# A change to a kernel

A Trainium2 kernel in Tile for eight cores. Each change is traced through the code before it is run; then its result is given, and at the end why.

## The inputs

From the reference program:

~~~python
D_MODEL = 1024
BATCH = 1
SEQ = 1024
DEPTH = 1
N_META = 16
CHUNK = 128
META_PAD = (-N_META) % CHUNK
RET_HEADS = 8
RET_DK = 64
RET_DV = 128
RET_QK_W = RET_HEADS * RET_DK
RET_V_W = RET_HEADS * RET_DV
MLA_HEADS = 8
MLA_Q_RANK = 384
MLA_KV_RANK = 256
MLA_NOPE = 64
MLA_ROPE = 32
MLA_DV = 64
MLA_QK = MLA_NOPE + MLA_ROPE
D_FF = ((-(-8 * D_MODEL // 3) + 255) // 256) * 256
ROPE_BASE = 10000.0
RMS_EPS = 1e-6
GN_EPS = 1e-5
SPLIT_SIZES = (RET_QK_W, RET_QK_W, RET_V_W, RET_V_W, MLA_Q_RANK, MLA_KV_RANK, MLA_ROPE, D_MODEL, D_MODEL)
SPLIT_IDX = tuple(int(s) for s in np.cumsum(SPLIT_SIZES)[:-1])
D_IN = int(sum(SPLIT_SIZES))
kernel_name = "hybrid_retention_mla_gated_encoder"
_drawn_inputs = setup_float32
def setup_float32(seed: int = 0) -> dict:
    key = jax.random.key(0)
    ks = jax.random.split(key, 24)
    f32 = jnp.float32
    def nrm(k, shape, fan_in):
        return jax.random.normal(k, shape, f32) * (fan_in ** -0.5)
    def gain(k, shape):
        return 1.0 + 0.02 * jax.random.normal(k, shape, f32)
    h_idx = jnp.arange(RET_HEADS, dtype=f32)
    gamma = 1.0 - 2.0 ** (-5.0 - h_idx)
    decay_base = jnp.log(-jnp.log(gamma))
    return {
        'x': jax.random.normal(ks[0], (BATCH, SEQ, D_MODEL), f32),
        'meta_tokens': jax.random.normal(ks[1], (N_META, D_MODEL), f32),
        'norm_mix_w': gain(ks[2], (DEPTH, D_MODEL)),
        'w_in': nrm(ks[3], (DEPTH, D_MODEL, D_IN), D_MODEL),
        'ret_decay_fwd': decay_base[None] + 0.05 * jax.random.normal(ks[4], (DEPTH, RET_HEADS), f32),
        'ret_decay_bwd': decay_base[None] + 0.05 * jax.random.normal(ks[5], (DEPTH, RET_HEADS), f32),
        'ret_gn_w': gain(ks[6], (DEPTH, RET_V_W)),
        'w_ret_out': nrm(ks[7], (DEPTH, RET_V_W, D_MODEL), RET_V_W),
        'mla_q_norm_w': gain(ks[8], (DEPTH, MLA_Q_RANK)),
        'w_uq': nrm(ks[9], (DEPTH, MLA_Q_RANK, MLA_HEADS * MLA_QK), MLA_Q_RANK),
        'mla_kv_norm_w': gain(ks[10], (DEPTH, MLA_KV_RANK)),
        'w_uk': nrm(ks[11], (DEPTH, MLA_KV_RANK, MLA_HEADS * MLA_NOPE), MLA_KV_RANK),
        'w_uv': nrm(ks[12], (DEPTH, MLA_KV_RANK, MLA_HEADS * MLA_DV), MLA_KV_RANK),
        'w_mla_out': nrm(ks[13], (DEPTH, MLA_HEADS * MLA_DV, D_MODEL), MLA_HEADS * MLA_DV),
        'w_o': nrm(ks[14], (DEPTH, D_MODEL, D_MODEL), D_MODEL),
        'norm_ffn_w': gain(ks[15], (DEPTH, D_MODEL)),
        'w_ffn_gate': nrm(ks[16], (DEPTH, D_MODEL, D_FF), D_MODEL),
        'w_ffn_up': nrm(ks[17], (DEPTH, D_MODEL, D_FF), D_MODEL),
        'w_ffn_down': nrm(ks[18], (DEPTH, D_FF, D_MODEL), D_FF),
        'norm_final_w': gain(ks[19], (D_MODEL,)),
    }
def setup_float32(seed=0):
    import zlib
    import numpy as np
    out = dict(_drawn_inputs(seed))
    spreads = {}
    factors = {'norm_mix_w': 3.718,
     'ret_gn_w': 7.971,
     'mla_q_norm_w': 8.0,
     'mla_kv_norm_w': 8.0,
     'norm_ffn_w': 12.805,
     'norm_final_w': 8.057}
    for name, (base, spread) in spreads.items():
        noise = np.random.default_rng([zlib.crc32(name.encode()), seed]).standard_normal(out[name].shape)
        drawn = base * np.exp(spread * noise) if base else spread * noise
        out[name] = __import__('jax').numpy.asarray(drawn.astype(out[name].dtype))
    for name, factor in factors.items():
        out[name] = (out[name] * factor).astype(out[name].dtype)
    return out
def setup_inputs():
    return {k: jnp.asarray(v).astype(jnp.bfloat16) for k, v in setup_float32(0).items()}
~~~

## The kernel

This version passes the check below.

~~~python
from contextlib import ExitStack
import numpy as np
import concourse.bass as bass
from concourse import mybir
F32, BF, FP16 = mybir.dt.float32, mybir.dt.bfloat16, mybir.dt.float16
AF, OP, AX = mybir.ActivationFunctionType, mybir.AluOpType, mybir.AxisListType
GROUP = [list(range(8))]
T, D, FF, NM = 1024, 1024, 2816, 16
SC = 96.0 ** -0.5
def input_shard_spec():
    m = ("core_a", "core_b", "hbm")
    return {
        "x": (None, m, None),
        "w_uq": (None, None, m),
        "w_uk": (None, None, m),
        "w_uv": (None, None, m),
        "ret_decay_fwd": (None, m),
        "ret_decay_bwd": (None, m),
        "ret_gn_w": (None, m),
    }
def rope_table(dim):
    half = dim // 2
    inv = (10000.0 ** (-np.arange(half, dtype=np.float32) / half)).astype(np.float32)
    ang = np.arange(T + NM, dtype=np.float32)[:, None] * inv[None, :]
    c, s = np.cos(ang), np.sin(ang)
    return np.stack([c, c], 1), np.stack([-s, s], 1)
def constants():
    rc, rs = rope_table(64)
    mc, ms = rope_table(32)
    ret = np.concatenate([rc[:, 0], rs.reshape(-1, 64)], 1)
    mla = np.concatenate([mc.reshape(-1, 32), ms.reshape(-1, 32)], 1)
    p = np.arange(128)
    cols = np.stack([127 - p, p, p + 1, 128 - p, np.maximum(15 - p, 0), 0 * p, 0 * p, 0 * p], 1)
    dec = np.concatenate([p[None] - p[:, None], cols], 1)
    cs = (np.concatenate([mla[16:, 0:32].T, mla[16:, 32:64].T], 0) * SC).astype(np.float16)
    rot = ret[16:].reshape(8, 128, 96).transpose(1, 0, 2).reshape(128, 768)
    rot = np.concatenate([rot, dec], 1).astype(np.float16)
    return ret[:16].astype(np.float16), mla.astype(np.float32), cs, rot
def kernel(tc, ins, outs):
    nc = tc.nc
    E = mybir.EngineType
    with (
        tc.sbuf_pool(name="sb", bufs=1) as sb,
        tc.psum_pool(name="ps", bufs=1) as ps,
        tc.manual_schedule(engines={E.PE, E.Activation, E.DVE, E.Pool, E.SP}),
    ):
        body(tc, nc, sb, ps, ins, outs[0])
def body(tc, nc, sb, ps, ins, out):
    ret_np, mla_np, cs_np, rot_np = constants()
    c_ret = nc.inline_tensor(ret_np, name="c_ret")
    c_mla = nc.inline_tensor(mla_np, name="c_mla")
    c_cs = nc.inline_tensor(cs_np, name="c_cs")
    c_rot = nc.inline_tensor(rot_np, name="c_rot")
    c_id16 = nc.inline_tensor(np.eye(128, dtype=np.float16), name="c_id16")
    w_in = ins["w_in"][0].rearrange("(k p) n -> p k n", p=128)
    SYNC = mybir.DependencyInfo(mybir.DependencyClass.Sync, mybir.DependencyReason.DATA)
    flat = lambda ap: ap.rearrange("p t f -> p (t f)")
    v4 = lambda ap: ap.rearrange("p (b t) -> p b t", t=128)
    big = lambda name: ps.tile([128, 2, 512], F32, name=name, tag="big", bufs=2)
    mm = lambda name: ps.tile([128, 512], F32, name=name, tag="mm", bufs=4)
    tr = lambda name: ps.tile([128, 1024], FP16, name=name, tag="mm", bufs=4)
    half = lambda hf: slice(4 * hf, 4 * hf + 4)
    cols = lambda c: slice(512 * c, 512 * c + 512)
    opened, streams = [], []
    def exchange(shared, sems=1):
        if opened:
            opened.pop().__exit__(None, None, None)
        cm = tc.collective(replica_groups=GROUP, shared_outs=shared, sems=sems, stream=len(streams))
        streams.append(cm)
        cc = cm.__enter__()
        opened.append(cm)
        return cc
    bulk = []
    def load(dst, src, bound=True):
        d = nc.sync.dma_start(out=dst, in_=src)
        if len(bulk) >= 3 and bound:
            tc.add_manual_dep(d.ins, bulk[-3].name, SYNC, reason="bounded prefetch")
        bulk.append(d.ins)
        return d
    def behind(d, trig):
        tc.add_manual_dep(d.ins, trig.ins.name, SYNC, reason="behind the exchange")
        return d
    def small(dst, src, eng):
        return eng.dma_start(out=dst, in_=src, allow_slow_non_contiguous=True)
    vec = lambda v, k: v[0].rearrange("(k p) -> p k", p=128)
    x_meta = sb.tile([16, D], BF, name="x_meta", tag="sA")
    nc.gpsimd.dma_start(out=x_meta[:], in_=ins["meta_tokens"][:, :])
    x_own = sb.tile([128, D], BF, name="x_own")
    nc.sync.dma_start(out=x_own[:], in_=ins["x"][0])
    id16 = sb.tile([128, 128], FP16, name="id16")
    nc.scalar.dma_start(out=id16[:], in_=c_id16[:, :])
    nwr = sb.tile([16, 128], BF, name="nwr")
    for i, key in enumerate(("norm_mix_w", "norm_ffn_w")):
        nc.scalar.dma_start(out=nwr[8 * i:8 * i + 8, :], in_=ins[key][0].rearrange("(k p) -> k p", p=128))
    wh = sb.tile([128, 8, 384], BF, name="wh", tag="wh")
    wc = sb.tile([128, 8, 672], BF, name="wc", tag="W")
    for cs in (slice(384, 672), slice(0, 384)):
        for i in range(2):
            nc.sync.dma_start(out=wc[:, 4 * i:4 * i + 4, cs], in_=w_in[:, 4 * i:4 * i + 4, 3072 + cs.start:3072 + cs.stop])
    ucall = sb.tile([128, 8, D], FP16, name="ucall", tag="U")
    call = sb.tile([128, 8, 768], FP16, name="call", tag="C")
    oall = sb.tile([128, 8, 64], FP16, name="oall")
    yall = sb.tile([128, 8, 128], FP16, name="yall")
    cc0 = exchange([ucall[:], call[:], oall[:], yall[:]], sems=5)
    pid = nc.partition_id()
    mrot_own = sb.tile([128, 64], F32, name="mrot_own")
    small(mrot_own[:], c_mla[bass.ds(pid * 128 + 16, 128), :], nc.gpsimd)
    qkw = sb.tile([128, 6], BF, name="qkw")
    small(qkw[:, 0:3], ins["mla_q_norm_w"][0].rearrange("(p k) -> p k", k=3), nc.sync)
    small(qkw[:, 3:5], ins["mla_kv_norm_w"][0].rearrange("(p k) -> p k", k=2), nc.sync)
    small(qkw[:, 5:6], ins["ret_gn_w"][0].rearrange("(p o) -> p o", o=1), nc.sync)
    wuq = sb.tile([128, 3, 96], BF, name="wuq")
    nc.sync.dma_start(out=wuq[:], in_=ins["w_uq"][0].rearrange("(p k) n -> p k n", k=3))
    wukv = sb.tile([128, 2, 2, 64], BF, name="wukv")
    small(wukv[:, 0], ins["w_uk"][0].rearrange("(p k) n -> p k n", k=2), nc.sync)
    small(wukv[:, 1], ins["w_uv"][0].rearrange("(p k) n -> p k n", k=2), nc.sync)
    def head_weights(parts):
        for off, base, n in parts:
            d = nc.sync.dma_start(out=wh[:, :, off:off + n], in_=w_in[:, :, bass.ds(pid * n + base, n)])
        return d
    head_weights(((0, 0, 64), (64, 512, 64)))
    mrotm = sb.tile([16, 64], F32, name="mrotm")
    nc.sync.dma_start(out=mrotm[:], in_=c_mla[0:16, :])
    qcs = sb.tile([128, T], FP16, name="qcs")
    nc.sync.dma_start(out=qcs[64:128, :], in_=c_cs[:, :])
    nhalf = sb.tile([128, 8], F32, name="nhalf")
    nc.vector.memset(nhalf[:], -0.5)
    ones = sb.tile([128, 128], FP16, name="ones")
    nc.vector.memset(ones[:], 1.0)
    cnat = sb.tile([128, 768], FP16, name="cnat")
    nc.vector.memset(cnat[:, 640:704], 0.0)
    nc.vector.memset(qcs[0:64, :], SC)
    av = sb.tile([128, 9, 65], FP16, name="av")
    nc.vector.memset(av[:, :, 64:65], 1.0)
    ak2 = sb.tile([97, T + NM], FP16, name="ak2")
    nc.vector.memset(ak2[96:97, :], 1.0)
    st = sb.tile([128, 8, 128], F32, name="st", tag="gd")
    nc.vector.memset(st[64:128, 0, :], 0.0)
    cmn = sb.tile([16, 384], FP16, name="cmn")
    nc.vector.memset(cmn[:, 256:320], 0.0)
    def rstd(dst, ms, eps, n=1, p=128):
        tmp = sb.tile([128, 8], F32, name="rtmp", bufs=4)
        nc.vector.tensor_scalar(tmp[:p, :n], ms, 1.0, eps, op0=OP.mult, op1=OP.add)
        return nc.gpsimd.tensor_tensor(dst, tmp[:p, :n], nhalf[:p, :n], op=OP.pow)
    junk = lambda: sb.tile([128, D], BF, name="junk", bufs=1)
    junkv = lambda: sb.tile([128, 512], BF, name="junkv", bufs=1)
    warm = lambda n: [nc.tensor.matmul(pw[:, 0:128], ones[:], ones[:], start=True, stop=True) for _ in range(n)]
    pw = mm("warm")
    warm(34)
    sso = sb.tile([128, 4], F32, name="sso")
    nc.scalar.activation(junk()[:, 0:512], x_own[:, 0:512], AF.Square, scale=1.0 / 32, accum_out=sso[:, 0:1])
    nc.vector.scalar_tensor_tensor(junkv()[:], x_own[:, 512:1024], 1.0 / D, x_own[:, 512:1024], op0=OP.mult, op1=OP.mult, accum_out=sso[:, 1:2])
    nwf = sb.tile([128, 2, 8], F32, name="nwf")
    r_own = sb.tile([128, 2], F32, name="r_own")
    rt = sb.tile([128, 1], F32, name="rt")
    nc.vector.scalar_tensor_tensor(rt[:], sso[:, 0:1], 1e-6, sso[:, 1:2], op0=OP.add, op1=OP.add)
    nc.gpsimd.tensor_tensor(r_own[:, 0:1], rt[:], nhalf[:, 0:1], op=OP.pow)
    nc.tensor.matmul(pw[:, 256:272], nwr[:], id16[0:16, 0:16], start=True, stop=True)
    nc.vector.tensor_copy(nwf[:].rearrange("p a k -> p (a k)"), pw[:, 256:272])
    dg = sb.tile([128, 128], FP16, name="dg", bufs=2)
    nc.vector.tensor_scalar(dg[:], id16[:], r_own[:, 0:1], None, op0=OP.mult)
    uT = sb.tile([128, 8, 128], FP16, name="uT")
    pto = [mm("pt_own0"), mm("pt_own1")]
    for k in range(8):
        nc.tensor.matmul(pto[k // 4][:, 128 * (k % 4):128 * (k % 4) + 128], x_own[:, 128 * k:128 * k + 128], dg[:], start=True, stop=True)
    nc.vector.tensor_tensor(uT[:, 4:8, :], v4(pto[1][:]), nwf[:, 0, 4:8].unsqueeze(2).to_broadcast((128, 4, 128)), op=OP.mult)
    for k in range(4):
        nc.scalar.activation(uT[:, k, :], pto[0][:, 128 * k:128 * k + 128], AF.Copy, scale=nwf[:, 0, k:k + 1])
    nc.scalar.activation(junk()[0:16, :], x_meta[:], AF.Square, scale=1.0 / 32, accum_out=sso[0:16, 3:4])
    def rope(dst, src, cos, sin, shape, eng, dt=F32):
        p, n, h = shape
        a, b = (sb.tile([128, 4 if h == 32 else 1, 2, h], dt, name=f"rope_{i}{h}", bufs=3)[:p, :n] for i in "ab")
        eng.tensor_tensor(a, src, cos, op=OP.mult)
        for i in range(2):
            eng.tensor_tensor(b[:, :, i, :], src[:, :, 1 - i, :], sin[:, :, i, :], op=OP.mult)
        eng.tensor_tensor(dst, a, b, op=OP.add)
    h16 = lambda ap: ap.rearrange("p (n a h) -> p n a h", n=1, a=2)
    pck, pcq = mm("pck"), mm("pcq")
    for k in range(8):
        nc.tensor.matmul(pck[:, 0:288], uT[:, k, :], wc[:, k, 384:672], start=k == 0, stop=k == 7)
    for k in range(8):
        nc.tensor.matmul(pcq[:, 0:384], uT[:, k, :], wc[:, k, 0:384], start=k == 0, stop=k == 7)
    ss = sb.tile([128, 4], F32, name="ss_c")
    rc = sb.tile([128, 4], F32, name="r_c")
    qkwf = sb.tile([128, 6], F32, name="qkwf")
    pack = sb.tile([128, 768], FP16, name="pack")
    nc.scalar.activation(junk()[:, 0:256], pck[:, 0:256], AF.Square, scale=1.0 / 16, accum_out=ss[:, 1:2])
    rstd(rc[:, 1:2], ss[:, 1:2], 1e-6)
    rstd(r_own[0:16, 1:2], sso[0:16, 3:4], 1e-6, p=16)
    rope(h16(cnat[:, 704:736]), h16(pck[:, 256:288]), h16(mrot_own[:, 0:32]), h16(mrot_own[:, 32:64]), (128, 1, 16), nc.vector)
    nc.vector.tensor_copy(cnat[:, 736:768], cnat[:, 704:736])
    pmaj = lambda ap, k: ap.rearrange("p (j k) -> p j k", k=k)
    kmaj = lambda ap, k: ap.rearrange("p (k j) -> p j k", k=k)
    nc.vector.tensor_scalar(kmaj(cnat[:, 384:640], 2), pmaj(pck[:, 0:256], 2), rc[:, 1:2], None, op0=OP.mult)
    nc.scalar.activation(junk()[:, 0:384], pcq[:, 0:384], AF.Square, scale=384.0 ** -0.5, accum_out=ss[:, 0:1])
    ptk, ptq = tr("pt_ck"), tr("pt_cq")
    for j in (3, 4, 5):
        nc.tensor.transpose(ptk[:, 128 * (j % 3):128 * (j % 3) + 128], cnat[:, 128 * j:128 * j + 128], id16[:])
    nc.vector.tensor_copy(pack[:, 384:768], ptk[:, 0:384])
    inc = cc0.remote_dma_broadcast_einops(call[:, :, 384:768], pack[:, 384:768], remote_sem=cc0.sems[0], repeat="R p f -> S p R f")
    rstd(rc[:, 0:1], ss[:, 0:1], 1e-6)
    dgm = sb.tile([16, 16], FP16, name="dgm")
    nc.vector.tensor_scalar(dgm[:], id16[0:16, 0:16], r_own[0:16, 1:2], None, op0=OP.mult)
    uTm = sb.tile([128, 8, 16], FP16, name="uTm")
    pt = mm("pt_meta")
    for k in range(8):
        nc.tensor.matmul(pt[:, 16 * k:16 * k + 16], x_meta[:, 128 * k:128 * k + 128], dgm[:], start=True, stop=True)
    nc.vector.tensor_tensor(uTm[:], pt[:, 0:128].rearrange("p (k t) -> p k t", k=8), nwf[:, 0, :].unsqueeze(2).to_broadcast((128, 8, 16)), op=OP.mult)
    nc.vector.tensor_copy(qkwf[:], qkw[:])
    wuqs = sb.tile([128, 3, 128], FP16, name="wuqs")
    wukvs = sb.tile([128, 2, 128], FP16, name="wukvs")
    for i in range(2):
        nc.vector.tensor_tensor(wukvs[:, :, 64 * i:64 * i + 64], wukv[:, i], qkwf[:, 3:5].unsqueeze(2).to_broadcast((128, 2, 64)), op=OP.mult)
    nc.vector.tensor_tensor(wuqs[:, :, 0:96], wuq[:], qkwf[:, 0:3].unsqueeze(2).to_broadcast((128, 3, 96)), op=OP.mult)
    nc.vector.tensor_copy(wuqs[:, :, 96:112], wuqs[:, :, 80:96])
    nc.vector.tensor_copy(wuqs[:, :, 112:128], wuqs[:, :, 64:80])
    nc.scalar.activation(kmaj(cnat[:, 0:384], 3), pmaj(pcq[:, 0:384], 3), AF.Copy, scale=rc[:, 0:1])
    for j in range(3):
        nc.tensor.transpose(ptq[:, 128 * j:128 * j + 128], cnat[:, 128 * j:128 * j + 128], id16[:])
    packed = nc.vector.tensor_copy(pack[:, 0:384], ptq[:, 0:384])
    behind(head_weights(((128, 1024, 128),)), packed)
    incq = cc0.remote_dma_broadcast_einops(call[:, :, 0:384], pack[:, 0:384], remote_sem=cc0.sems[4], repeat="R p f -> S p R f")
    pcm = mm("pcm")
    for k in range(8):
        nc.tensor.matmul(pcm[0:16, 0:288], uTm[:, k, :], wc[:, k, 384:672], start=k == 0, stop=k == 7)
    nc.scalar.activation(junk()[0:16, 0:256], pcm[0:16, 0:256], AF.Square, scale=1.0 / 16, accum_out=ss[0:16, 2:3])
    rstd(rc[0:16, 2:3], ss[0:16, 2:3], 1e-6, p=16)
    inc0 = cc0.remote_dma_broadcast_einops(ucall[:], flat(uT[:]), remote_sem=cc0.sems[1], repeat="R p f -> S p R f")
    cc0.wait_inc(cc0.sems[0], inc, acquire=[call[:, :, 384:768]], expected_ns=3000)
    cc0.wait_inc(cc0.sems[4], incq, acquire=[call[:, :, 0:384]], expected_ns=5500)
    cc0.wait_inc(cc0.sems[1], inc0, acquire=[ucall[:]], expected_ns=11000)
    id32 = sb.tile([128, 128], F32, name="id32")
    first_w = nc.gpsimd.tensor_copy(id32[:], id16[:])
    behind(head_weights(((256, 2048, 128),)), first_w)
    crotm = sb.tile([16, 96], FP16, name="crotm")
    behind(nc.sync.dma_start(out=crotm[:], in_=c_ret[:, :]), first_w)
    dcy = sb.tile([128, 2], BF, name="dcy")
    for i, key in enumerate(("ret_decay_fwd", "ret_decay_bwd")):
        small(dcy[:, i:i + 1], ins[key][0:1, 0:1].to_broadcast((128, 1)), nc.sync)
    crd = sb.tile([128, 904], FP16, name="crd")
    nc.sync.dma_start(out=crd[:], in_=c_rot[:, :])
    crot = crd[:, 0:768].rearrange("p (t f) -> p t f", t=8)
    cdec = crd[:, 768:904]
    def ring(name, k, n, src, at=None, bound=True):
        at = sb.tile([128, 4096], BF, name=name, tag="ring", bufs=9) if at is None else at
        r = at[:, :k * n].rearrange("p (k n) -> p k n", k=k)
        for h in range(2):
            load(r[:, h * k // 2:(h + 1) * k // 2], src[:, h * k // 2:(h + 1) * k // 2], bound)
        return r
    wg = [ring(f"wg{i}", 8, 512, w_in[:, :, 3744 + 512 * i:4256 + 512 * i]) for i in range(4)]
    wro, wmo, wo = ([ring(f"{key}{i}", 4, D, ins[key][0].rearrange("(k p) n -> p k n", p=128)[:, 4 * i:4 * i + 4, :]) for i in range(n)]
                    for key, n in (("w_ret_out", 2), ("w_mla_out", 1), ("w_o", 2)))
    wf_bc = sb.tile([128, D], BF, name="wf_bc")
    load(wf_bc[:], ins["norm_final_w"].rearrange("(o d) -> o d", o=1).to_broadcast((128, D)))
    FCH = [(512 * i, min(512, FF - 512 * i)) for i in range(6)]
    w_gate = ins["w_ffn_gate"][0].rearrange("(k p) n -> p k n", p=128)
    w_up = ins["w_ffn_up"][0].rearrange("(k p) n -> p k n", p=128)
    w_down = ins["w_ffn_down"][0].rearrange("(k p) n -> p k n", p=128)
    prj = sb.tile([128, 9, 256], FP16, name="prj", tag="P")
    def meta_ret():
        pmm = mm("pmm")
        for k in range(8):
            nc.tensor.matmul(pmm[0:16, 0:256], uTm[:, k, :], wh[:, k, 0:256], start=k == 0, stop=k == 7)
        nc.scalar.copy(prj[0:16, 8, 0:256], pmm[0:16, 0:256])
    xTo = sb.tile([128, 2, 512], BF, name="xTo")
    def x_transposed():
        for a in range(2):
            ptx = mm("ptx")
            for b in range(4):
                k = 4 * a + b
                nc.tensor.matmul(ptx[:, 128 * b:128 * b + 128], x_own[:, 128 * k:128 * k + 128], id16[:], start=True, stop=True)
            nc.scalar.copy(xTo[:, a, :], ptx[:])
    sel = sb.tile([128, 96], FP16, name="sel")
    nc.gpsimd.tensor_copy(sel[:], id16[:, 0:96])
    nc.gpsimd.tensor_copy(sel[96:128, 64:96], id16[96:128, 96:128])
    idn = sb.tile([128, 128], FP16, name="idn")
    nc.gpsimd.tensor_scalar(idn[:], id16[:], -1.0, None, op0=OP.mult)
    gnh = sb.tile([128, 1], F32, name="gnh")
    nc.gpsimd.tensor_scalar(gnh[:], qkwf[:, 5:6], 0.5, None, op0=OP.mult)
    cmeta = sb.tile([128, 3, 16], FP16, name="cmeta")
    rgt = sb.tile([128, 8, 128], FP16, name="rgt", tag="rgt")
    sg = sb.tile([128, 8, 128], FP16, name="sg", tag="sg")
    qkr = sb.tile([128, 9, 128], FP16, name="qkr")
    qfb = sb.tile([128, 8, 128], FP16, name="qfb", tag="qfb")
    kfb = sb.tile([128, 9, 128], FP16, name="kfb", tag="kfb")
    ed = sb.tile([128, 4], F32, name="ed")
    dm = sb.tile([128, 128], F32, name="dm")
    mask = sb.tile([128, 128], F32, name="mask")
    wv = sb.tile([128, 8], F32, name="wv")
    wks = sb.tile([128, 8], F32, name="wks")
    r4 = lambda ap: ap.rearrange("p t (b h) -> p t b h", b=2)
    def rot(p, t0, n, c, tab, eng):
        ts, cs = slice(t0, t0 + n), slice(c, c + 64)
        rope(r4(qkr[:p, ts, cs]), r4(prj[:p, ts, cs]), tab[:, :, 0:32].unsqueeze(2).to_broadcast((p, n, 2, 32)), r4(tab[:, :, 32:96]), (p, n, 32), eng, FP16)
    def ret_proj(t):
        pm = mm("pm")
        for k in range(8):
            nc.tensor.matmul(pm[:, 0:256], ucall[:, t, 128 * k:128 * k + 128], wh[:, k, 0:256], start=k == 0, stop=k == 7)
        nc.scalar.copy(prj[:, t, :], pm[:, 0:256])
    phg = [None, None]
    def ret_g(hf):
        phg[hf] = mm("phg")
        for i in range(4):
            for k in range(8):
                nc.tensor.matmul(phg[hf][:, 128 * i:128 * i + 128], ucall[:, 4 * hf + i, 128 * k:128 * k + 128], wh[:, k, 256:384], start=k == 0, stop=k == 7)
        nc.scalar.activation(rgt[:, half(hf), :], v4(phg[hf][:]), AF.Tanh, scale=0.5)
    def decays_a():
        nc.scalar.activation(ed[:, 0:2], dcy[:], AF.Exp)
        nc.gpsimd.tensor_copy(ed[0:64, 2:3], ed[0:64, 0:1])
        nc.gpsimd.tensor_copy(ed[64:128, 2:3], ed[64:128, 1:2])
        for c, e in ((0, 0), (1, 1), (2, 0), (3, 1), (4, 0)):
            nc.gpsimd.tensor_scalar(wv[:, c:c + 1], cdec[:, 128 + c:129 + c], ed[:, e:e + 1], None, op0=OP.mult)
        nc.gpsimd.tensor_scalar(wv[:, 5:6], ed[:, 2:3], 128.0, None, op0=OP.mult)
        nc.vector.tensor_scalar(dm[:], cdec[:, 0:128], ed[:, 0:1], None, op0=OP.mult)
        nc.gpsimd.tensor_scalar(ed[:, 3:4], ed[:, 1:2], -1.0, None, op0=OP.mult)
        nc.vector.scalar_tensor_tensor(dm[:], cdec[:, 0:128], ed[:, 3:4], dm[:], op0=OP.mult, op1=OP.max)
    def decays_b():
        nc.scalar.activation(wv[:, 0:6], wv[:, 0:6], AF.Exp, scale=-1.0)
        nc.scalar.activation(mask[:], dm[:], AF.Exp, scale=-1.0)
        nc.gpsimd.tensor_scalar(wks[:, 0:5], wv[:, 0:5], 0.125, None, op0=OP.mult)
        rot(16, 8, 1, 64, crotm[:].unsqueeze(1), nc.gpsimd)
        nc.gpsimd.tensor_scalar(kfb[0:16, 8, 0:64], qkr[0:16, 8, 64:128], wks[0:16, 4:5], None, op0=OP.mult)
    def ret_rot(hf):
        hs = half(hf)
        rot(128, 4 * hf, 4, 64, crot[:, hs], nc.vector)
        for i in range(2):
            nc.vector.tensor_scalar(kfb[:, hs, 64 * i:64 * i + 64], qkr[:, hs, 64:128], wks[:, i:i + 1], None, op0=OP.mult)
        rot(128, 4 * hf, 4, 0, crot[:, hs], nc.gpsimd)
    def ret_q(hf):
        hs = half(hf)
        for i in range(2):
            nc.vector.tensor_scalar(qfb[:, hs, 64 * i:64 * i + 64], qkr[:, hs, 0:64], wv[:, 2 + i:3 + i], None, op0=OP.mult)
    def ret_sg(hf):
        hs = half(hf)
        nc.vector.scalar_tensor_tensor(sg[:, hs, :], rgt[:, hs, :], 1.0, v4(phg[hf][:]), op0=OP.add, op1=OP.mult)
    keys = call[:, :, 640:768]
    aq = sb.tile([128, T], FP16, name="aq")
    aq2 = sb.tile([97, T], FP16, name="aq2")
    mx = sb.tile([128, 8], F32, name="mx")
    mxm = sb.tile([128, 8], F32, name="mxm")
    nm = sb.tile([128, 8], FP16, name="nm")
    on = sb.tile([128, 8, 64], FP16, name="on")
    pTT = []
    rs_o = sb.tile([128, 8], F32, name="rs_o")
    def meta_c():
        nc.vector.tensor_scalar(kmaj(cmn[:, 0:256], 2), pmaj(pcm[0:16, 0:256], 2), rc[0:16, 2:3], None, op0=OP.mult)
        rope(h16(cmn[:, 320:352]), h16(pcm[0:16, 256:288]), h16(mrotm[:, 0:32]), h16(mrotm[:, 32:64]), (16, 1, 16), nc.vector)
        nc.vector.tensor_copy(cmn[:, 352:384], cmn[:, 320:352])
    def meta_t():
        pt = tr("pt_cm")
        for j in range(3):
            nc.tensor.transpose(pt[:, 16 * j:16 * j + 16], cmn[:, 128 * j:128 * j + 128], id16[0:16, 0:16])
        nc.vector.tensor_copy(flat(cmeta[:]), pt[:, 0:48])
    def mla_q(hf):
        pq = mm("pq")
        for k in range(3):
            nc.tensor.matmul(pq[:], wuqs[:, k, :], call[:, half(hf), 128 * k:128 * k + 128], start=k == 0, stop=k == 2)
        nc.vector.tensor_tensor(aq[:, cols(hf)], pq[:], qcs[:, cols(hf)], op=OP.mult)
    def mla_k(hf):
        pk = mm("pk")
        for k in range(2):
            nc.tensor.matmul(pk[0:64, :], wukvs[:, k, 0:64], call[:, half(hf), 384 + 128 * k:512 + 128 * k], start=k == 0, stop=k == 1)
        nc.scalar.copy(keys[0:64, half(hf), :], v4(pk[0:64, :]))
    def mla_km():
        pk = mm("pk")
        for k in range(2):
            nc.tensor.matmul(pk[0:64, 0:16], wukvs[:, k, 0:64], cmeta[:, k, :], start=k == 0, stop=k == 1)
        nc.scalar.copy(cmeta[0:64, 2, :], pk[0:64, 0:16])
        pv = mm("pvm")
        for k in range(2):
            nc.tensor.matmul(pv[0:16, 0:64], cmeta[:, k, :], wukvs[:, k, 64:128], start=k == 0, stop=k == 1)
        nc.scalar.copy(av[0:16, 8, 0:64], pv[0:16, 0:64])
    def mla_mm():
        psm = mm("psm")
        for t in range(8):
            nc.tensor.matmul(psm[:, 16 * t:16 * t + 16], aq[:, 128 * t:128 * t + 128], cmeta[:, 2, :], start=True, stop=True)
        nc.vector.reduce_max(out=mxm[:], in_=psm[:, 0:128].rearrange("p (t m) -> p t m", t=8), axis=AX.X)
    def mla_ak2():
        nc.gpsimd.tensor_copy(ak2[0:96, 0:T].rearrange("p (t f) -> p t f", t=8), keys[0:96])
        nc.gpsimd.tensor_copy(ak2[0:96, T:T + NM], cmeta[0:96, 2, :])
    def mla_max(t):
        pS = big("pS")
        for j in range(2):
            nc.tensor.matmul(pS[:, j, :], aq[:, 128 * t:128 * t + 128], keys[:, 4 * j:4 * j + 4, :], start=True, stop=True)
        nc.vector.reduce_max(out=mx[:, t:t + 1], in_=pS[:], axis=AX.XY)
        if t % 4 == 3:
            nc.vector.tensor_tensor(nm[:, half(t // 4)], mx[:, half(t // 4)], mxm[:, half(t // 4)], op=OP.max)
    def mla_sel(hf):
        p2 = mm("p2")
        nc.tensor.matmul(p2[0:96, :], sel[:], aq[:, cols(hf)], start=True, stop=True)
        nc.scalar.copy(aq2[0:96, cols(hf)], p2[0:96, :])
    def mla_row(hf):
        pr = mm("pr")
        for i in range(4):
            t = 4 * hf + i
            nc.tensor.matmul(pr[96:97, 128 * i:128 * i + 128], nm[:, t:t + 1], idn[:], start=True, stop=True)
        nc.vector.tensor_copy(aq2[96:97, cols(hf)], pr[96:97, :])
    def mla_exp(hf, j):
        if j == 0:
            pTT.append(sb.tile([128, 9, 512], FP16, name=f"pT{hf}", tag="W"))
        pS = big("pST")
        for a in range(2):
            kt = 2 * j + a
            nc.tensor.matmul(pS[:, a, :], ak2[0:97, 128 * kt:128 * kt + 128], aq2[:, cols(hf)], start=True, stop=True)
        nc.scalar.activation(pTT[hf][:, 2 * j:2 * j + 2, :], pS[:], AF.Exp)
    def mla_expm(hf):
        pS = mm("pSm")
        nc.tensor.matmul(pS[0:16, :], ak2[0:97, T:T + NM], aq2[:, cols(hf)], start=True, stop=True)
        nc.scalar.activation(pTT[hf][0:16, 8, :], pS[0:16, :], AF.Exp)
    def mla_v():
        pv = mm("pv")
        pvv = pv[:].rearrange("p (t f) -> p t f", t=8)
        for t in range(8):
            for k in range(2):
                nc.tensor.matmul(pvv[:, t, :], call[:, t, 384 + 128 * k:512 + 128 * k], wukvs[:, k, 64:128], start=k == 0, stop=k == 1)
        nc.scalar.copy(av[:, 0:8, 0:64], pvv)
    def mla_pv(hf):
        hs = half(hf)
        po = mm("po")
        pov = po[:, 0:260].rearrange("p (t f) -> p t f", t=4)
        for i in range(4):
            for kt in (8, 0, 1, 2, 3, 4, 5, 6, 7):
                kp = 128 if kt < 8 else 16
                nc.tensor.matmul(pov[:, i, :], pTT[hf][:kp, kt, 128 * i:128 * i + 128], av[:kp, kt, :], start=kt == 8, stop=kt == 7)
        nc.vector.reciprocal(rs_o[:, hs], pov[:, :, 64])
        nc.vector.tensor_tensor(on[:, hs, :], pov[:, :, 0:64], rs_o[:, hs].unsqueeze(2).to_broadcast((128, 4, 64)), op=OP.mult)
    def mla_send():
        inc = cc0.remote_dma_broadcast_einops(oall[:], on[:], remote_sem=cc0.sems[2], rearrange="R p S f -> S p R f")
        cc0.wait_inc(cc0.sems[2], inc, acquire=[oall[:]], expected_ns=2500)
    stb = sb.tile([128, 8, 128], BF, name="stb", tag="sA")
    qT = sb.tile([64, 8, 128], FP16, name="rqT", tag="rqT")
    kT = sb.tile([64, 8, 128], FP16, name="rkT", tag="rkT")
    qfbT = sb.tile([128, 8, 128], FP16, name="qfbT", tag="rqfbT")
    vb = prj[:, :, 128:256]
    smk = sb.tile([128, 8, 128], BF, name="smk")
    yT = sb.tile([128, 8, 128], FP16, name="yT", tag="rkT")
    ygn = sb.tile([128, 8, 128], FP16, name="ygn", tag="rgt")
    yg = sb.tile([128, 8, 128], FP16, name="yg", tag="qfb")
    mv = sb.tile([128, 8, 2], F32, name="mv")
    rs_y = sb.tile([128, 8], F32, name="rs_y")
    nb = sb.tile([128, 8], F32, name="nb")
    pys = [None, None]
    def ret_tr(i):
        src, dst, w = ((qkr[:, 0:8, 0:64], qT, 64), (qkr[:, 0:8, 64:128], kT, 64), (qfb, qfbT, 128))[i]
        pt = tr("pt_r") if i == 2 else ps.tile([128, 2048], FP16, name="pt_r", tag="big", bufs=2)[:, 0:1024]
        for t in range(8):
            nc.tensor.transpose(pt[0:w, 128 * t:128 * t + 128], src[:, t, :], id16[:])
        if i == 0:
            nc.scalar.activation(flat(dst[:]), pt[0:w, :], AF.Copy, scale=0.125)
        else:
            nc.scalar.copy(flat(dst[:]), pt[0:w, :])
    def ret_state():
        for a in range(2):
            pst = mm("pst")
            pv_ = v4(pst[:])
            for s in range(4 * a, 4 * a + 4):
                if s == 0:
                    nc.tensor.matmul(pv_[0:64, 0, :], kfb[0:16, 8, 0:64], prj[0:16, 8, 128:256], start=True, stop=True)
                    continue
                nc.tensor.matmul(pv_[0:64, s % 4, :], kfb[:, s - 1, 0:64], prj[:, s - 1, 128:256], start=True, stop=True)
                nc.tensor.matmul(pv_[64:128, s % 4, :], kfb[:, 8 - s, 64:128], prj[:, 8 - s, 128:256], start=True, stop=True)
            for s in range(4 * a, 4 * a + 4):
                if s == 0:
                    nc.vector.tensor_copy(st[0:64, 0, :], pv_[0:64, 0, :])
                else:
                    nc.vector.scalar_tensor_tensor(st[:, s, :], st[:, s - 1, :], wv[:, 5:6], pv_[:, s % 4, :], op0=OP.mult, op1=OP.add)
    def ret_stb():
        nc.gpsimd.tensor_copy(stb[0:64], st[0:64])
        nc.scalar.copy(stb[64:128], st[64:128, ::-1, :])
    def ret_score(hf):
        psS = mm("psS")
        for i in range(4):
            t = 4 * hf + i
            nc.tensor.matmul(psS[:, 128 * i:128 * i + 128], kT[:, t, :], qT[:, t, :], start=True, stop=True)
        nc.vector.tensor_tensor(smk[:, half(hf), :], v4(psS[:]), mask[:].unsqueeze(1).to_broadcast((128, 4, 128)), op=OP.mult)
    def ret_y(hf):
        py = pys[hf] = mm("py")
        for i in range(4):
            t = 4 * hf + i
            o = py[:, 128 * i:128 * i + 128]
            nc.tensor.matmul(o, smk[:, t, :], vb[:, t, :], start=True, stop=False)
            nc.tensor.matmul(o, qfbT[:, t, :], stb[:, t, :], start=False, stop=True)
        st6 = sb.tile([128, 4, 6], F32, name="st6", bufs=2)
        for i in range(4):
            t = 4 * hf + i
            nc.vector.bn_stats(st6[:, i, :], py[:, 128 * i:128 * i + 128])
        for i in range(4):
            nc.vector.bn_aggr(mv[:, 4 * hf + i, :], st6[:, i, :])
        rstd(rs_y[:, half(hf)], mv[:, half(hf), 1], 1e-5, n=4)
    def ret_norm(hf):
        hs = half(hf)
        if hf:
            for i in range(4):
                t = 4 * hf + i
                nc.vector.tensor_scalar(ygn[:, t, :], pys[hf][:, 128 * i:128 * i + 128], mv[:, t, 0:1], rs_y[:, t:t + 1], op0=OP.subtract, op1=OP.mult)
            return
        nc.vector.scalar_tensor_tensor(nb[:, hs], mv[:, hs, 0], -1.0, rs_y[:, hs], op0=OP.mult, op1=OP.mult)
        for i in range(4):
            t = 4 * hf + i
            nc.scalar.activation(ygn[:, t, :], pys[hf][:, 128 * i:128 * i + 128], AF.Identity, scale=rs_y[:, t:t + 1], bias=nb[:, t:t + 1])
    def ret_gate(hf):
        hs = half(hf)
        nc.vector.tensor_tensor(yg[:, hs, :], ygn[:, hs, :], sg[:, hs, :], op=OP.mult)
    def ret_send():
        pt = tr("pt_y")
        for t in range(8):
            nc.tensor.transpose(pt[:, 128 * t:128 * t + 128], yg[:, t, :], id16[:])
        nc.vector.tensor_scalar(flat(yT[:]), pt[:], gnh[:], None, op0=OP.mult)
        inc = cc0.remote_dma_broadcast_einops(yall[:], yT[:], remote_sem=cc0.sems[3], rearrange="R p S f -> S p R f")
        cc0.wait_inc(cc0.sems[3], inc, acquire=[yall[:]], expected_ns=2500)
    gt = sb.tile([128, 4, 512], FP16, name="gt")
    pgs = [None] * 4
    def gates(c, part=None):
        if part in (None, 0):
            pgs[c] = mm("pg")
        for b in range(4) if part is None else (2 * part, 2 * part + 1):
            for k in range(8):
                nc.tensor.matmul(pgs[c][:, 128 * b:128 * b + 128], wg[c][:, k, 128 * b:128 * b + 128], uT[:, k, :], start=k == 0, stop=k == 7)
        if part in (None, 1):
            nc.scalar.activation(gt[:, c, :], pgs[c][:], AF.Tanh, scale=0.5)
    def proj(dst, w, src, nk, b0, n):
        for k in range(nk):
            for b in range(n):
                cs = slice(128 * (b0 + b), 128 * (b0 + b) + 128)
                nc.tensor.matmul(dst[:, 128 * b:128 * b + 128], w[k // 4][:, k % 4, cs], src[:, k, :], start=k + b == 0, stop=k + b == nk + n - 2)
    mla_k(0)
    mla_k(1)
    meta_c()
    mla_q(0)
    mla_q(1)
    mla_max(0)
    x_transposed()
    mla_max(1)
    meta_t()
    mla_km()
    mla_max(2)
    mla_mm()
    mla_v()
    mla_max(3)
    mla_sel(0)
    mla_sel(1)
    mla_ak2()
    ret_proj(0)
    mla_row(0)
    mla_max(4)
    ret_proj(1)
    meta_ret()
    mla_exp(0, 0)
    mla_max(5)
    ret_proj(2)
    mla_exp(0, 1)
    mla_max(6)
    ret_proj(3)
    mla_exp(0, 2)
    mla_max(7)
    decays_a()
    ret_proj(4)
    mla_exp(0, 3)
    mla_expm(0)
    decays_b()
    ret_rot(0)
    mla_row(1)
    ret_proj(5)
    ret_proj(6)
    ret_q(0)
    ret_proj(7)
    spare = sb.tile([128, 2, 4096], BF, name="spareU", tag="U")
    spare = [spare[:, 0, :], spare[:, 1, :], sb.tile([128, 4096], BF, name="spareC", tag="C")[:]]
    wgu, wdn = [], []
    for c, (o, n) in enumerate(FCH):
        wgu.append([ring(f"w{a}{c}", 8, n, w[:, :, o:o + n], spare.pop(0) if spare else None) for a, w in (("gate", w_gate), ("up", w_up))])
    for o, n, kk in ((0, 384, 8), (384, 384, 8), (768, 256, 16)):
        for k0 in range(0, 22, kk):
            k1 = min(22, k0 + kk)
            wdn.append((o, n, k0, k1, ring(f"wdown{o}_{k0}", k1 - k0, n, w_down[:, k0:k1, o:o + n], bound=False)))
    ret_rot(1)
    mla_pv(0)
    ret_state()
    ret_tr(1)
    ret_tr(0)
    ret_stb()
    ret_q(1)
    mla_exp(1, 0)
    ret_g(0)
    ret_tr(2)
    ret_score(0)
    ret_score(1)
    ret_sg(0)
    ret_g(1)
    ret_y(0)
    ret_y(1)
    ret_sg(1)
    mla_exp(1, 1)
    gates(0)
    ret_norm(0)
    mla_exp(1, 2)
    ret_norm(1)
    gates(1)
    mla_exp(1, 3)
    mla_expm(1)
    ret_gate(0)
    ret_gate(1)
    ret_send()
    gates(2)
    mla_pv(1)
    mla_send()
    gates(3)
    oT = sb.tile([128, 4, 128], FP16, name="oT")
    mb = sb.tile([128, 8, 128], F32, name="mb", tag="gd")
    mT = sb.tile([128, 8, 128], BF, name="mT", tag="rqT")
    gtv = lambda i, b0, n: v4(flat(gt[:, 2 * i:2 * i + 2, :]))[:, b0:b0 + n, :]
    for b0, n in ((0, 4), (4, 4)):
        pyr = mm("pyr")
        proj(pyr, wro, yall, 8, b0, n)
        if b0 == 0:
            pt = tr("pt_o")
            for k in range(4):
                nc.tensor.transpose(pt[:, 128 * k:128 * k + 128], flat(oall[:, 2 * k:2 * k + 2, :]), id16[:])
            nc.scalar.copy(flat(oT[:]), pt[:, 0:512])
        nc.vector.scalar_tensor_tensor(mb[:, b0:b0 + n, :], gtv(0, b0, n), 1.0, v4(pyr[:, 0:128 * n]), op0=OP.add, op1=OP.mult)
    for b0, n in ((0, 2), (2, 3), (5, 3)):
        pym = mm("pym")
        proj(pym, wmo, oT, 4, b0, n)
        ma = sb.tile([128, 4, 128], F32, name="ma", tag="g1", bufs=2)[:, 0:n, :]
        nc.vector.scalar_tensor_tensor(ma, gtv(1, b0, n), 1.0, v4(pym[:, 0:128 * n]), op0=OP.add, op1=OP.mult)
        nc.vector.tensor_tensor(mT[:, b0:b0 + n, :], ma, mb[:, b0:b0 + n, :], op=OP.add)
    h2T = sb.tile([128, 8, 128], F32, name="h2T", tag="P")
    u2T = sb.tile([128, 8, 128], BF, name="u2T", tag="sA")
    sqT = sb.tile([128, 8, 128], BF, name="sqT", tag="sg")
    xTv = v4(flat(xTo[:]))
    for b0, n in ((0, 4), (4, 3), (7, 1)):
        ph = mm("ph")
        proj(ph, wo, mT, 8, b0, n)
        bs = slice(b0, b0 + n)
        nc.vector.scalar_tensor_tensor(h2T[:, bs, :], v4(ph[:, 0:128 * n]), 0.5, xTv[:, bs, :], op0=OP.mult, op1=OP.add)
        nc.vector.tensor_tensor(u2T[:, bs, :], h2T[:, bs, :], nwf[:, 1, bs].unsqueeze(2).to_broadcast((128, n, 128)), op=OP.mult)
        nc.scalar.activation(sqT[:, bs, :], h2T[:, bs, :], AF.Square)
    sq = sb.tile([128, 6], F32, name="sq")
    r2 = sb.tile([128, 2], F32, name="r2")
    r2b = sb.tile([128, 128], FP16, name="r2b")
    aT = sb.tile([128, 22, 128], BF, name="aT", tag="W")
    def ffn_half(c, a):
        n = FCH[c][1]
        pg = mm("pgu")
        for k in range(8):
            for b in range(n // 128):
                nc.tensor.matmul(pg[:, 128 * b:128 * b + 128], wgu[c][a][:, k, 128 * b:128 * b + 128], u2T[:, k, :], start=k + b == 0, stop=k + b == 6 + n // 128)
        return pg
    def factor_a():
        pss = big("pss")[:, 0, :]
        for b in range(8):
            nc.tensor.matmul(pss[:, 0:1], sqT[:, b, :], ones[:, 0:1], start=b == 0, stop=b == 7)
        nc.vector.tensor_scalar(sq[:, 5:6], pss[:, 0:1], 1.0 / D, None, op0=OP.mult)
        rstd(r2[:, 0:1], sq[:, 5:6], 1e-6)
        dg2 = sb.tile([128, 128], FP16, name="dg", bufs=2)
        nc.vector.tensor_scalar(dg2[:], id16[:], r2[:, 0:1], None, op0=OP.mult)
        return dg2
    def factor_b(dg2):
        prb = big("prb")[:, 0, :]
        nc.tensor.matmul(prb[:, 0:128], ones[:], dg2[:], start=True, stop=True)
        nc.vector.tensor_copy(r2b[:], prb[:, 0:128])
    h2 = sb.tile([128, D], F32, name="h2", tag="wh")
    def h2_natural():
        ptn = big("ptn")
        for b in range(8):
            nc.tensor.transpose(ptn[:, b // 4, 128 * (b % 4):128 * (b % 4) + 128], h2T[:, b, :], id32[:])
        nc.scalar.copy(h2[:].rearrange("p (a f) -> p a f", a=2), ptn[:])
    for c, (o, n) in enumerate(FCH):
        nb_ = n // 128
        pg = ffn_half(c, 0)
        if c == 0:
            dg2 = factor_a()
            h2_natural()
        pu = ffn_half(c, 1)
        if c == 0:
            factor_b(dg2)
            yfin = sb.tile([128, 8, D], BF, name="yfin", tag="U")
            rall = sb.tile([128, 8, 1], F32, name="rall")
            cc4 = exchange([yfin[:], rall[:]], sems=5)
        rb = r2b[:].unsqueeze(1).to_broadcast((128, nb_, 128))
        g1 = sb.tile([128, 512], F32, name="g1", bufs=2)
        nc.vector.tensor_tensor(v4(g1[:, 0:n]), v4(pg[:, 0:n]), rb, op=OP.mult)
        sl = sb.tile([128, 512], BF, name="sl", bufs=2)
        nc.scalar.activation(sl[:, 0:n], g1[:, 0:n], AF.Silu)
        sr = sb.tile([128, 512], BF, name="sr", bufs=2)
        nc.vector.tensor_tensor(v4(sr[:, 0:n]), v4(sl[:, 0:n]), rb, op=OP.mult)
        nc.vector.tensor_tensor(flat(aT[:, 4 * c:4 * c + nb_, :]), pu[:, 0:n], sr[:, 0:n], op=OP.mult)
    yo = sb.tile([128, D], BF, name="yo", tag="rqfbT")
    h3 = sb.tile([128, D], F32, name="h3", tag="gd")
    pd = [big("pd"), big("pd")]
    PIECES = ((0, 384, pd[0][:, 0, 0:384]), (384, 384, pd[1][:, 0, 0:384]), (768, 128, pd[0][:, 1, 0:128]), (896, 128, pd[1][:, 1, 0:128]))
    for q, (o, n, pq) in enumerate(PIECES):
        cs = slice(o, o + n)
        for wo_, wn, k0, k1, w in wdn:
            if wo_ <= o < wo_ + wn:
                for k in range(k0, k1):
                    nc.tensor.matmul(pq, aT[:, k, :], w[:, k - k0, o - wo_:o - wo_ + n], start=k == 0, stop=k == 21)
        nc.vector.tensor_tensor(h3[:, cs], pq, h2[:, cs], op=OP.add)
        nc.vector.tensor_tensor(yo[:, cs], h3[:, cs], wf_bc[:, cs], op=OP.mult)
        nc.scalar.activation(junk()[:, 0:n], h3[:, cs], AF.Square, scale=1.0 / 32, accum_out=sq[:, q:q + 1])
        if q == 2:
            nc.vector.reduce_sum(out=sq[:, 4:5], in_=sq[:, 0:3], axis=AX.X)
        inc = cc4.remote_dma_broadcast_einops(yfin[:, :, cs], yo[:, cs], remote_sem=cc4.sems[q], repeat="R p f -> S p R f")
    nc.vector.scalar_tensor_tensor(sq[:, 5:6], sq[:, 3:4], 1e-6, sq[:, 4:5], op0=OP.add, op1=OP.add)
    nc.gpsimd.tensor_tensor(r2[:, 1:2], sq[:, 5:6], nhalf[:, 0:1], op=OP.pow)
    inc2 = cc4.remote_dma_broadcast_einops(rall[:], r2[:, 1:2], remote_sem=cc4.sems[4], repeat="R p f -> S p R f")
    for q, (o, n, pq) in enumerate(PIECES):
        cc4.wait_inc(cc4.sems[q], inc, acquire=[yfin[:, :, o:o + n]], expected_ns=3000)
    cc4.wait_inc(cc4.sems[4], inc2, acquire=[rall[:]], expected_ns=2000)
    opened.pop().__exit__(None, None, None)
    out_t = out[0].rearrange("(r p) d -> p r d", p=128)
    nc.vector.tensor_scalar(yfin[:, 0, 0:512], yfin[:, 0, 0:512], rall[:, 0, 0:1], None, op0=OP.mult)
    nc.vector.tensor_scalar(yfin[:, 0, 512:1024], yfin[:, 0, 512:1024], rall[:, 0, 0:1], None, op0=OP.mult)
    for r in (1, 2, 4, 5, 3, 6, 7):
        if r in (3, 6):
            nc.scalar.activation(yfin[:, r, :], yfin[:, r, :], AF.Copy, scale=rall[:, r, 0:1])
        else:
            nc.vector.tensor_scalar(yfin[:, r, :], yfin[:, r, :], rall[:, r, 0:1], None, op0=OP.mult)
    nc.sync.dma_start(out=out_t[:, 0, 0:512], in_=yfin[:, 0, 0:512])
    nc.sync.dma_start(out=out_t[:, 0, 512:1024], in_=yfin[:, 0, 512:1024])
    for lo, hi in ((1, 3), (3, 6), (6, 8)):
        nc.sync.dma_start(out=out_t[:, lo:hi, :], in_=yfin[:, lo:hi, :])
~~~

## The check

Each version is built for the chip and then run in the instruction-level simulator with its race detector on. The run must end, and the outputs must be finite and agree with the reference within bounds. A version can fail by a data race, a semaphore race, a deadlock, NaN or inf, wrong values, a read of memory that it has not written, or a refusal by the build. The simulator fills memory that was never written with NaN and refuses most reads of bytes that still belong to an earlier tile. Tile gives a tile its slot at its first write; tiles of one tag take their slots in the order in which the code first writes them, while other ready work may be reordered; a deadlock over slots is found when the kernel is built. The race detector takes semaphore waits and drains, with what follows from them, as order. Queue order serves between TensorE's matmuls and transposes, except in the row-tile case below; on another engine it does not order a compute instruction's write after an earlier compute instruction's read, whatever the distance. It also counts as data races, when nothing orders them, two engines on one PSUM bank and 32-partition quadrant, reads included; two matmuls from different row tiles of one tiling mode into one bank and quadrant; and two Pool instructions in which different Q7 cores both read or both write the same 16 partitions, the cores being counted from each operand's start partition. A wait on an engine's compute instruction covers its earlier compute instructions. Most reads of SBUF or PSUM bytes last written under another tensor's name are refused, padding included.

## Change 1, to the kernel above

~~~diff
--- before.py
+++ after.py
@@ -85,13 +85,13 @@
     vec = lambda v, k: v[0].rearrange("(k p) -> p k", p=128)
     x_meta = sb.tile([16, D], BF, name="x_meta", tag="sA")
     nc.gpsimd.dma_start(out=x_meta[:], in_=ins["meta_tokens"][:, :])
+    nwr = sb.tile([16, 128], BF, name="nwr")
+    for i, key in enumerate(("norm_mix_w", "norm_ffn_w")):
+        nc.gpsimd.dma_start(out=nwr[8 * i:8 * i + 8, :], in_=ins[key][0].rearrange("(k p) -> k p", p=128))
     x_own = sb.tile([128, D], BF, name="x_own")
     nc.sync.dma_start(out=x_own[:], in_=ins["x"][0])
     id16 = sb.tile([128, 128], FP16, name="id16")
     nc.scalar.dma_start(out=id16[:], in_=c_id16[:, :])
-    nwr = sb.tile([16, 128], BF, name="nwr")
-    for i, key in enumerate(("norm_mix_w", "norm_ffn_w")):
-        nc.scalar.dma_start(out=nwr[8 * i:8 * i + 8, :], in_=ins[key][0].rearrange("(k p) -> k p", p=128))
     wh = sb.tile([128, 8, 384], BF, name="wh", tag="wh")
     wc = sb.tile([128, 8, 672], BF, name="wc", tag="W")
     for cs in (slice(384, 672), slice(0, 384)):
@@ -298,12 +298,14 @@
             nc.tensor.matmul(pm[:, 0:256], ucall[:, t, 128 * k:128 * k + 128], wh[:, k, 0:256], start=k == 0, stop=k == 7)
         nc.scalar.copy(prj[:, t, :], pm[:, 0:256])
     phg = [None, None]
-    def ret_g(hf):
-        phg[hf] = mm("phg")
-        for i in range(4):
+    def ret_g(hf, part=None):
+        if not part:
+            phg[hf] = mm("phg")
+        for i in range(4) if part is None else (2 * part, 2 * part + 1):
             for k in range(8):
                 nc.tensor.matmul(phg[hf][:, 128 * i:128 * i + 128], ucall[:, 4 * hf + i, 128 * k:128 * k + 128], wh[:, k, 256:384], start=k == 0, stop=k == 7)
-        nc.scalar.activation(rgt[:, half(hf), :], v4(phg[hf][:]), AF.Tanh, scale=0.5)
+        if part != 0:
+            nc.scalar.activation(rgt[:, half(hf), :], v4(phg[hf][:]), AF.Tanh, scale=0.5)
     def decays_a():
         nc.scalar.activation(ed[:, 0:2], dcy[:], AF.Exp)
         nc.gpsimd.tensor_copy(ed[0:64, 2:3], ed[0:64, 0:1])
@@ -434,7 +436,7 @@
     vb = prj[:, :, 128:256]
     smk = sb.tile([128, 8, 128], BF, name="smk")
     yT = sb.tile([128, 8, 128], FP16, name="yT", tag="rkT")
-    ygn = sb.tile([128, 8, 128], FP16, name="ygn", tag="rgt")
+    ygn = sb.tile([128, 8, 128], FP16, name="ygn")
     yg = sb.tile([128, 8, 128], FP16, name="yg", tag="qfb")
     mv = sb.tile([128, 8, 2], F32, name="mv")
     rs_y = sb.tile([128, 8], F32, name="rs_y")
@@ -448,7 +450,7 @@
         if i == 0:
             nc.scalar.activation(flat(dst[:]), pt[0:w, :], AF.Copy, scale=0.125)
         else:
-            nc.scalar.copy(flat(dst[:]), pt[0:w, :])
+            (nc.scalar.copy if i == 2 else nc.vector.tensor_copy)(flat(dst[:]), pt[0:w, :])
     def ret_state():
         for a in range(2):
             pst = mm("pst")
@@ -530,35 +532,35 @@
     mla_q(1)
     mla_max(0)
     x_transposed()
+    meta_t()
     mla_max(1)
-    meta_t()
+    meta_ret()
+    mla_max(2)
     mla_km()
-    mla_max(2)
     mla_mm()
     mla_v()
     mla_max(3)
     mla_sel(0)
     mla_sel(1)
+    ret_proj(0)
     mla_ak2()
-    ret_proj(0)
     mla_row(0)
     mla_max(4)
     ret_proj(1)
-    meta_ret()
     mla_exp(0, 0)
     mla_max(5)
+    decays_a()
     ret_proj(2)
     mla_exp(0, 1)
     mla_max(6)
+    decays_b()
     ret_proj(3)
     mla_exp(0, 2)
     mla_max(7)
-    decays_a()
+    ret_rot(0)
     ret_proj(4)
     mla_exp(0, 3)
     mla_expm(0)
-    decays_b()
-    ret_rot(0)
     mla_row(1)
     ret_proj(5)
     ret_proj(6)
@@ -578,32 +580,33 @@
     ret_state()
     ret_tr(1)
     ret_tr(0)
+    mla_exp(1, 0)
     ret_stb()
     ret_q(1)
-    mla_exp(1, 0)
-    ret_g(0)
+    ret_g(0, 0)
     ret_tr(2)
     ret_score(0)
     ret_score(1)
+    ret_g(0, 1)
+    ret_y(0)
+    ret_y(1)
     ret_sg(0)
     ret_g(1)
-    ret_y(0)
-    ret_y(1)
-    ret_sg(1)
     mla_exp(1, 1)
-    gates(0)
     ret_norm(0)
     mla_exp(1, 2)
     ret_norm(1)
-    gates(1)
-    mla_exp(1, 3)
-    mla_expm(1)
+    ret_sg(1)
+    gates(0)
     ret_gate(0)
     ret_gate(1)
     ret_send()
-    gates(2)
+    mla_exp(1, 3)
+    mla_expm(1)
+    gates(1)
     mla_pv(1)
     mla_send()
+    gates(2)
     gates(3)
     oT = sb.tile([128, 4, 128], FP16, name="oT")
     mb = sb.tile([128, 8, 128], F32, name="mb", tag="gd")
~~~

### Trace

1. The hunks in order.
 - `nwr` is allocated earlier, and its two DMAs move from the ACT queue to the Pool queue.
 - `ret_g` gains `part`: tile `phg[hf]` (tag "mm"), column blocks 0-1 or 2-3, with the tanh only when `part != 0`.
 - `ygn` leaves tag "rgt" for its own slot (8 x 128 x 2 = 2048 B).
 - `ret_tr(1)` evacuates on VectorE instead of ScalarE.
 - The call list is reordered: `meta_t`, `meta_ret`, `mla_km`, `mla_ak2`, `decays_a`, `decays_b` and `ret_rot(0)`.
 - The tail is reordered: `mla_exp(1,0)`, the split `ret_g(0,..)`, `ret_y` before `ret_sg(0)`, `ret_sg(1)` after both norms, `gates` later, and `ret_send` before `mla_exp(1,3)`.

2. `nwr`. The sources are bf16 and so is the tile, so no cast occurs; a Pool-queue DMA is legal with or without one. The two writes cover rows 0-7 and 8-15. The reader `nc.tensor.matmul(pw[:, 256:272], nwr[:], ...)` reads all 16 rows of the same tile, and Tile tracks its RAW edge on both DMAs. Only arrival time changes.

3. `ret_g`. With part=0, `not part` holds, so a tile is made and i runs 0,1. With part=1 no tile is made, i runs 2,3, then tanh reads all 512 columns. With None, i runs over 0..3 and both ends execute. All columns are therefore written before tanh and before `ret_sg`. Each 128-column group finishes its k loop before the next `start`, and the Trainium skill's PSUM page says `first_mm` clears bits, not data; part 1 leaves columns 0-255 intact. Matmuls issued in between go to other tiles, hence other banks.

4. `ret_tr(1)`. `nc.vector.tensor_copy(flat(dst[:]), pt[0:w, :])` has w=64, a fp16 PSUM source and a fp16 SBUF destination. VectorE reads PSUM in any dtype, so this is legal. `kT` is read by `ret_score` under its own name. The "big" slot is released by this copy. On VectorE it stands behind `ret_state`'s operations, whose inputs PE issued earlier, so no cycle forms.

5. Space for `ygn`. Large items in bytes:
 - ring 73728, U 16384, C 12288, W 10752 and wh 6144 make 119296.
 - Rope buffers 6 x 512 + 6 x 128 = 3840; prj 4608; gd, gt, g1, and sl with sr at 4096 each = 16384; running sum 144128.
 - The 2 KiB-sized tiles (sA, x_own, yall, qcs, ak2, junk, uT, wf_bc, xTo, rgt, sg, qkr, qfb, kfb, aq, aq2, rqT, rkT, rqfbT, smk, ygn) come to about 43.6 KB; running sum about 187.7 KB.
 - The remaining small tiles (cnat, pack, crd, av, oall, on, oT, junkv, masks, weights and the rest) come to about 19 KB.
 The total is close to 206,700 B against about 208 KiB. About 6 KB stays free, so the new slot fits.

6. `ygn` order. Formerly its first write needed `rgt` released by `ret_sg(1)`. Now `ret_norm(0)` and `ret_norm(1)` precede `ret_sg(1)`; under the old tag that would have been a cycle, and the new tag removes it. `ret_gate` reads `ygn` and `sg`, both complete in the code above it. `yg` in tag "qfb" is first written after `ret_tr(2)` read `qfb`.

7. Early reorder, reads before writes.
 - `meta_t` reads `cmn`, written by `meta_c` two calls above the maxima.
 - `meta_ret` reads `uTm` and `wh[:, k, 0:256]`, all loads issued before; it writes `prj[0:16, 8]`.
 - `mla_km` needs `cmeta` from `meta_t`: still later. `mla_mm` follows `mla_km`, and `mxm` is first used in `mla_max(3)`, after `mla_mm`.
 - `mla_ak2` reads `keys` and `cmeta[0:96, 2]`, both written; `mla_exp(0,0)` reads `ak2` afterwards.
 - `decays_b` rotates `prj[:16, 8, 64:128]`: `meta_ret` is earlier. `wv`, `dm` come from `decays_a`.
 - `ret_rot(0)` reads `prj` t=0..3; `ret_proj(3)` is two calls above it. `wks` comes from `decays_b`.
 - `dcy`, `crd`, `crotm` are loaded ahead of the ring DMAs on SP.
 Every read has its writer above it.

8. Does Pool get new neighbours with clashing cores? Its compute order remains `mla_ak2`, `decays_a`, `decays_b`, the q half of `ret_rot(0)`, then `ret_rot(1)`, `stb` and the `rstd` powers. The start-64 copy in `decays_a` still stands between the same Pool neighbours. Tile generates the semaphores for its data dependencies; no new pair appears.

9. The "mm" pool with four slots, around the tail. First writes go in the order phg0, pt_r, psS0, psS1, py0, py1, phg1, pg0. Question: does `py0` need `phg0`'s slot? `phg0` ends at `ret_sg(0)`, which VectorE runs after the `bn_stats` of both `py`. If slots were strictly cyclic, py0 (fifth) would wait for `ret_sg(0)` behind its own `bn_stats`: a cycle.

10. Slots, however, come from a free pool as tiles are released. py0 takes the slot of `pt_r`, freed by the ScalarE copy into `qfbT`, or of psS0, freed by the mask multiply. py1 and phg1 take the next two. Live then: phg0, py0, py1, phg1 = 4. No fifth is wanted before `ret_sg(0)`: the next mm tile is pg0 in `gates(0)`, after `ret_sg(0)`, both norms and `ret_sg(1)`. `mla_exp(1,1)` and `(1,2)` use "big". `ret_sg(0)` waits only for tanh of phg0, issued earlier on ACT. No cycle remains on that allocation rule.

11. Later tiles: pg0, pt_y, pSm, pg1, po, pg2, pg3. Each is evacuated right behind its matmuls, so four slots suffice.

12. "big" and "W": `mla_exp(1,0)` first writes pT1 in tag "W" (one slot); pT0's last readers are in `mla_pv(0)`, above. The two `pt_r` tiles on "big" end at the VectorE copy and the ScalarE activation, issued before `mla_exp(1,0)`'s matmuls need them.

13. SP: `spareU` waits for `ucall`, last read in `ret_g(1)`. `ret_g` needs only `wh` and `ucall`; `gates` reads `wg`, loaded earlier. Nothing before `ret_g(1)` waits for the blocked SP queue.

14. PSUM conflicts between engines: tanh and `ret_sg` both read `phg`, ordered by `rgt`. `py` is read by `bn_stats`, then by ACT through `nb`, which depends on `mv`. Tile also serializes same-bank pairs of two engines.

15. Exchanges: `ret_send` still precedes `mla_send` on every core, and each send precedes its wait. `yall` and `oall` keep sems[3] and sems[2]. `mla_pv(1)` comes after `mla_expm(1)`.

16. Weighing: no missing writer, illegal operand, space overflow or unordered access was found. The riskiest point is `py0` being allocated while `phg0` lives; it closes because `pt_r` and both `psS` are released by operations issued ahead and the slot is taken from the free pool. A cyclic allocator would give a deadlock, the main residual risk. The forecast is a pass.

Verdict before the run: it passes the check (chance of passing: 77 in 100).

### Result

The version passed the check.

## Why change 1 passed

A near version deadlocked:

~~~text
concourse.bass_interp.DeadlockException: Deadlock detected!
Tile ygn_398 (needed by I-997, InstTensorScalarPtr from kernel.py::497) is waiting for a slot of tag 'rgt' of pool 'sb' (bufs=1); all of that tag's slots are held by rgt_375.
Tile wgate2_696 (needed by I-697, InstDMACopy from kernel.py::75) is waiting for a slot of tag 'ring' of pool 'sb' (bufs=9); all of that tag's slots are held by w_mla_out0_354, w_o0_357, w_o1_360, w_ret_out0_348, w_ret_out1_351, wg1_339, wg2_342, wg3_345, wup1_693.
If the tiles on a line above must be live at the same time, raise bufs= for their tag or give some of them another tag.
[cut]
~~~

From that version to this one:

~~~diff
--- before.py
+++ after.py
@@ -437,5 +437,5 @@
     smk = sb.tile([128, 8, 128], BF, name="smk")
     yT = sb.tile([128, 8, 128], FP16, name="yT", tag="rkT")
-    ygn = sb.tile([128, 8, 128], FP16, name="ygn", tag="rgt")
+    ygn = sb.tile([128, 8, 128], FP16, name="ygn")
     yg = sb.tile([128, 8, 128], FP16, name="yg", tag="qfb")
     mv = sb.tile([128, 8, 2], F32, name="mv")
~~~

The place most likely to break is `ygn` together with the moved `ret_sg(1)`. `sg` is made from `rgt`, and `ret_sg(1)` is the last reader of `rgt`. In this version `ret_norm(0)` and `ret_norm(1)` stand ahead of `ret_sg(1)`, and `ret_norm(1)` writes `ygn` on the same VectorE queue that later runs `ret_sg(1)`.

The line `ygn = sb.tile([128, 8, 128], FP16, name="ygn")` gives `ygn` its own slot, so its first write does not need `rgt` released. The near version differs only there. With `tag="rgt"` and one slot, its build reports that `ygn_398`, needed by the `InstTensorScalarPtr` I-997, waits for a slot held by `rgt_375`. Counted from the hunk headers, line 497 is the `nc.vector.tensor_scalar` that writes `ygn` in `ret_norm(1)`. It waits for the release of `rgt`, and the release waits for `ret_sg(1)` behind it.

The `wgate2_696` line is likely a consequence: `wg1` is still held because `gates(1)` comes after `ret_send`, which needs `yg` and so `ygn`.

The kernel before the change shared the tag safely because `ret_sg(1)` preceded `ret_norm(0)`. The deciding rule, from the message and the statement of the check, is that a tile takes its slot at first write, and only once the holder is released.

On a chip. No chip run of this version is shown, and a pass in the simulator leaves that open.

The trace in hindsight. The forecast was right. Step 6 decided it: the old tag would make a cycle with the norms ahead of `ret_sg(1)`, and the own slot removes it. The near version's message confirms that.

Step 7 has two wrong counts. "written by `meta_c` two calls above the maxima": `meta_c` is three calls above `mla_max(0)`, with `mla_q(0)` and `mla_q(1)` between. "`ret_proj(3)` is two calls above it": it is three above `ret_rot(0)`, with `mla_exp(0, 2)` and `mla_max(7)` between. Neither changes an order.

The pass settles the doubt of steps 9, 10 and 16 over `py0` and `phg0`, and shows that the new slot fits, as step 5 estimated.

To carry over. When calls on an in-order engine are reordered under a manual schedule, check for each one-slot tag that the last reader of the old tile still stands ahead of the first write of the new one. If it does not, and the last reader stands behind that write on the same queue, put the calls back in order, raise `bufs=` for the tag, or give one of the tiles another tag.
